# A change to a kernel

A Trainium2 kernel in Tile. Each change is traced through the code before it is run; then its result is given, and at the end why.

## The inputs

From the reference program:

~~~python
D_MODEL = 1024
BATCH = 1
SEQ = 2048
DEPTH = 1
CHUNK = 64
N_META = 16
N_MIXERS = 4
NORM_EPS = 1e-6
S5_GROUP = 16
S5_GROUPS = D_MODEL // S5_GROUP
S5_STATE = 64
S5_DT_MIN = 1e-3
S5_DT_MAX = 1e-1
RG_WIDTH = (4 * D_MODEL // 3) // 64 * 64
RG_BLOCKS = 16
RG_BLOCK = RG_WIDTH // RG_BLOCKS
RG_CONV = 4
RG_C = 8.0
SB_HEADS = 16
SB_HEAD_DIM = D_MODEL // SB_HEADS
SB_QBLOCK = 128
HG_HEADS = 8
HG_HEAD_DIM = D_MODEL // HG_HEADS
HG_BLOCK = math.gcd(CHUNK, N_META)
D_FF = (8 * D_MODEL // 3 + 127) // 128 * 128
FFN_CONV = 3
kernel_name = 'hybrid_streaming_encoder'
_first_inputs = setup_inputs
_narrow_inputs = setup_inputs
~~~

The reference program's inputs, by name, type and shape:

~~~text
x: float32 [1, 2048, 1024]
meta_tokens: float32 [16, 1024]
norm_mix: float32 [1, 1024]
norm_ffn: float32 [1, 1024]
s5_w_in: float32 [1, 1024, 1024]
s5_lam_re: float32 [1, 64, 64]
s5_lam_im: float32 [1, 64, 64]
s5_log_dt: float32 [1, 64]
s5_b_re: float32 [1, 64, 64, 16]
s5_b_im: float32 [1, 64, 64, 16]
s5_c_re: float32 [1, 64, 16, 64]
s5_c_im: float32 [1, 64, 16, 64]
s5_d: float32 [1, 1024]
s5_w_glu: float32 [1, 1024, 2048]
rg_w_in: float32 [0, 1024, 2688]
rg_conv_w: float32 [0, 4, 1344]
rg_conv_b: float32 [0, 1344]
rg_w_a: float32 [0, 16, 84, 84]
rg_b_a: float32 [0, 1344]
rg_w_i: float32 [0, 16, 84, 84]
rg_b_i: float32 [0, 1344]
rg_lambda: float32 [0, 1344]
rg_w_out: float32 [0, 1344, 1024]
sb_w_qkv: float32 [0, 1024, 3072]
sb_q_norm: float32 [0, 64]
sb_k_norm: float32 [0, 64]
sb_w_out: float32 [0, 1024, 1024]
hg_w_in: float32 [0, 1024, 4096]
hg_gamma: float32 [1, 1024]
hg_o_norm: float32 [0, 1024]
hg_w_out: float32 [0, 1024, 1024]
ffn_w_up: float32 [1, 1024, 5632]
ffn_conv_w: float32 [1, 3, 5632]
ffn_conv_b: float32 [1, 5632]
ffn_w_down: float32 [1, 2816, 1024]
~~~

## The kernel

This version passes the check below.

~~~python
import math
from contextlib import ExitStack
import concourse.bass as bass
import concourse.tile as tile
from concourse import mybir
from concourse.masks import make_identity
from concourse._compat import with_exitstack
F16 = mybir.dt.float16
F32 = mybir.dt.float32
AF = mybir.ActivationFunctionType
ALU = mybir.AluOpType
P = 128
D = 1024
DK = 8
T = 16
NCB = 8
G = 8
FF = 2816
NF = 22
EPS = 1e-6
WS = 16.0
YS = 0.25
GS = 64.0
AS = 1.0 / 16.0
def _split(v, bits):
    m, e = math.frexp(v)
    return math.ldexp(math.floor(m * 2.0 ** bits), e - bits)
TWO_PI = 2.0 * math.pi
CW1 = _split(TWO_PI, 10)
CW2 = _split(TWO_PI - CW1, 10)
CW3 = TWO_PI - CW1 - CW2
RND = 1.5 * 2.0 ** 23
PI_IN = 3.1415925
@with_exitstack
def tile_kernel(ctx: ExitStack, tc: tile.TileContext, x, meta, norm_mix, norm_ffn, w_in, lam_re, lam_im, log_dt,
                b_re, b_im, c_re, c_im, d_skip, w_glu, w_up, conv_w, conv_b, w_down, out):
    nc = tc.nc
    V, A, PE, PO, SY = nc.vector, nc.scalar, nc.tensor, nc.gpsimd, nc.sync
    x3 = x[0].rearrange("(k t) d -> t k d", t=T)
    o3 = out[0].rearrange("(k t) d -> t k d", t=T)
    const = ctx.enter_context(tc.tile_pool(name="const", bufs=1))
    dram = ctx.enter_context(tc.tile_pool(name="dram", bufs=1, space=bass.MemoryType.DRAM))
    ident = const.tile([P, P], F32, name="ident")
    make_identity(nc, ident)
    mhalf = const.tile([P, 1], F32, name="mhalf")
    V.memset(mhalf, -0.5)
    gains = const.tile([P, 16], F32, name="gains")
    cwt = const.tile([P, 4, 44], F32, name="cwt")
    yd = dram.tile([T, P, D], F32, name="yd")
    ymd = dram.tile([P, 2, NCB], F32, name="ymd")
    h1d = dram.tile([T, P, D], F32, name="h1d")
    wud = dram.tile([44, P, DK, 2, P], F16, name="wud")
    wdd = dram.tile([NF, P, 2, D], F16, name="wdd")
    def rstd_of(pool, ss, n, nm):
        ms = pool.tile([P, 1], F32, tag="ms", name=f"ms{nm}")
        PO.tensor_scalar(ms[:n], ss[:n], 1.0 / D, EPS, op0=ALU.mult, op1=ALU.add)
        r = pool.tile([P, 1], F32, tag="rs", name=f"rs{nm}")
        PO.tensor_tensor(r[:n], ms[:n], mhalf[:n], op=ALU.pow)
        return r
    def mm3(ps, sh, sl, mh, ml, first, last):
        PE.matmul(out=ps, lhsT=sh, rhs=mh, start=first, stop=False)
        PE.matmul(out=ps, lhsT=sh, rhs=ml, start=False, stop=False)
        PE.matmul(out=ps, lhsT=sl, rhs=mh, start=False, stop=last)
    with ExitStack() as c2:
        big = c2.enter_context(tc.tile_pool(name="big", bufs=1))
        ld = c2.enter_context(tc.tile_pool(name="ld", bufs=2))
        s5 = c2.enter_context(tc.tile_pool(name="s5", bufs=1))
        ps_u = c2.enter_context(tc.tile_pool(name="ps_u", bufs=2, space=bass.MemoryType.PSUM))
        ps_v = c2.enter_context(tc.tile_pool(name="ps_v", bufs=1, space=bass.MemoryType.PSUM))
        ps_t = c2.enter_context(tc.tile_pool(name="ps_t", bufs=2, space=bass.MemoryType.PSUM))
        ps_y = c2.enter_context(tc.tile_pool(name="ps_y", bufs=2, space=bass.MemoryType.PSUM))
        hnT = [big.tile([P, DK, T, P], F16, name=f"hnT{i}") for i in range(2)]
        hmT = [big.tile([P, DK, T], F16, name=f"hmT{i}") for i in range(2)]
        def load_x(r):
            n = P if r < T else T
            xt = ld.tile([P, D], F32, tag="xt", bufs=3, name=f"xt{r}")
            SY.dma_start(out=xt[:n], in_=x3[T - 1 - r] if r < T else meta)
            return xt
        def norm_a(r, xt):
            n = P if r < T else T
            lo = ld.tile([P, D], F16, tag="lo", name=f"lo{r}")
            ss = ld.tile([P, 1], F32, tag="ss", name=f"ss{r}")
            A.activation(lo[:n], xt[:n], AF.Square, accum_out=ss[:n])
            return lo, rstd_of(ld, ss, n, f"a{r}")
        def norm_b(r, xt, lo, rs):
            n = P if r < T else T
            hi = ld.tile([P, D], F16, tag="hi", name=f"hi{r}")
            A.activation(hi[:n], xt[:n], AF.Copy, scale=rs[:n])
            V.scalar_tensor_tensor(lo[:n], xt[:n], rs[:n], hi[:n], op0=ALU.mult, op1=ALU.subtract)
            for t, s in zip(hnT if r < T else hmT, (hi, lo)):
                SY.dma_start_transpose(out=t[:, :, r, :] if r < T else t, in_=s[:n])
        NG = NCB * G
        pre = s5.tile([P, NG, T + 1], F32, name="pre")
        pim = s5.tile([P, NG, T + 1], F32, name="pim")
        coef = s5.tile([P, 4, NG], F32, name="coef")
        asc = s5.tile([P, 7, 2, 32], F32, name="asc")
        sgn = const.tile([P, 1], F32, name="sgn")
        eye = const.tile([P, T], F32, name="eye")
        ddg = s5.tile([P, 16, T], F32, name="ddg")
        def setup():
            gst = ld.tile([16, P], F32, tag="gst", bufs=1, name="gst")
            SY.dma_start(out=gst[0:8], in_=norm_mix[0].rearrange("(a p) -> a p", p=P))
            SY.dma_start(out=gst[8:16], in_=norm_ffn[0].rearrange("(a p) -> a p", p=P))
            tg = ps_t.tile([P, 512], F32, tag="t", name="tg")
            PE.transpose(out=tg[:, 0:16], in_=gst, identity=ident[:16, :16])
            V.tensor_scalar(gains, tg[:, 0:16], WS, None, op0=ALU.mult)
            zero = ld.tile([P, 7 * T], F32, tag="zero", bufs=1, name="zero")
            V.memset(zero, 0.0)
            for i in range(2):
                A.dma_start(out=kd[i].rearrange("h g x -> (h g) x")[:, 0:7 * T], in_=zero)
        def params():
            V.memset(sgn[0:64], 1.0)
            V.memset(sgn[64:128], -1.0)
            lst = ld.tile([64, 2, 2, 64], F32, tag="lst", bufs=1, name="lst")
            for i, l in enumerate((lam_re, lam_im)):
                for c in range(2):
                    A.dma_start(out=lst[:, i, c], in_=l[0])
            ldt = ld.tile([64, 1], F32, tag="ldt", bufs=1, name="ldt")
            A.dma_start(out=ldt, in_=log_dt.rearrange("a g -> g a"))
            dcol = ld.tile([P, 16], F32, tag="dcol", bufs=1, name="dcol")
            V.memset(dcol, 0.0)
            for i in range(4):
                A.dma_start(out=dcol[32 * i:32 * i + 16],
                            in_=d_skip[0].rearrange("(cb i h) -> i h cb", i=4, h=16)[i])
            def tmp(nm):
                t = ld.tile([P, NG], F32, tag=f"q_{nm}", bufs=1, name=f"q_{nm}")
                return t
            ee, mag, n, s, hs, co, abm = (tmp(v) for v in ("ee", "mag", "n", "s", "hs", "co", "abm"))
            V.memset(ee, math.e)
            dt = ld.tile([64, 1], F32, tag="dt", bufs=1, name="dt")
            yield
            PO.tensor_tensor(dt, ee[:64, 0:1], ldt, op=ALU.pow)
            yield
            zst = ld.tile([64, 2, 2, 64], F32, tag="zst", bufs=1, name="zst")
            V.tensor_scalar(zst, lst, dt, None, op0=ALU.mult)
            yield
            lam = ld.tile([P, 4, NG], F32, tag="lam", bufs=1, name="lam")
            tl = ps_t.tile([P, 4, NG], F32, tag="t", name="tl")
            for j, src in enumerate((lst, zst)):
                for i in range(2):
                    PE.transpose(out=tl[:, 2 * j + i], in_=src[:, i].rearrange("g c p -> g (c p)"),
                                 identity=ident[:64, :64])
            V.tensor_copy(lam, tl)
            lr, li, z, an = (lam[:, i] for i in range(4))
            yield
            for i in range(8):
                PO.tensor_tensor(mag[:, 8 * i:8 * i + 8], ee[:, 8 * i:8 * i + 8], z[:, 8 * i:8 * i + 8], op=ALU.pow)
                if i % 2:
                    yield
            for i in range(4):
                V.tensor_copy(eye[32 * i:32 * i + 32], ident[32 * i:32 * i + 32, 32 * i:32 * i + 16])
            V.tensor_scalar(n, an, 1.0 / TWO_PI, RND, op0=ALU.mult, op1=ALU.add)
            V.tensor_tensor(ddg, dcol.unsqueeze(2).to_broadcast([P, 16, T]),
                            eye.unsqueeze(1).to_broadcast([P, 16, T]), op=ALU.mult)
            V.tensor_scalar(n, n, -RND, None, op0=ALU.add)
            for cst in (CW1, CW2, CW3):
                V.scalar_tensor_tensor(an, n, -cst, an, op0=ALU.mult, op1=ALU.add)
            V.tensor_scalar(an, an, PI_IN, -PI_IN, op0=ALU.min, op1=ALU.max)
            yield
            A.activation(s, an, AF.Sin)
            A.activation(hs, an, AF.Sin, scale=0.5)
            den, t1, t2, cr, ci = (tmp(v) for v in ("den", "t1", "t2", "cr", "ci"))
            V.memset(pre[:, :, 0], 1.0)
            V.memset(pim[:, :, 0], 0.0)
            V.tensor_tensor(t1, lr, lr, op=ALU.mult)
            V.tensor_tensor(t2, li, li, op=ALU.mult)
            V.tensor_tensor(den, t1, t2, op=ALU.add)
            V.reciprocal(den, den)
            yield
            ar, ai = pre[:, :, 1], pim[:, :, 1]
            V.tensor_tensor(co, hs, hs, op=ALU.mult)
            V.tensor_scalar(co, co, -2.0, 1.0, op0=ALU.mult, op1=ALU.add)
            V.tensor_tensor(ai, mag, s, op=ALU.mult)
            V.tensor_tensor(ar, mag, co, op=ALU.mult)
            V.tensor_scalar(abm, ar, -1.0, None, op0=ALU.add)
            yield
            V.tensor_tensor(t1, abm, lr, op=ALU.mult)
            V.tensor_tensor(t2, ai, li, op=ALU.mult)
            V.tensor_tensor(s, ai, lr, op=ALU.mult)
            V.tensor_tensor(co, abm, li, op=ALU.mult)
            V.tensor_tensor(t1, t1, t2, op=ALU.add)
            V.tensor_tensor(s, s, co, op=ALU.subtract)
            V.tensor_tensor(cr, t1, den, op=ALU.mult)
            V.tensor_tensor(ci, s, den, op=ALU.mult)
            V.tensor_copy(coef[:, 0], cr)
            V.tensor_scalar(coef[:, 1], ci, sgn, -1.0, op0=ALU.mult, op1=ALU.mult)
            V.tensor_scalar(coef[:, 2], cr, sgn, -1.0, op0=ALU.mult, op1=ALU.mult)
            V.tensor_copy(coef[:, 3], ci)
            yield
            m = 1
            while m < T:
                a_ = slice(1, m + 1)
                b_ = slice(m + 1, 2 * m + 1)
                sh = [P, NG, m]
                cr_, ci_ = (t[:, :, m:m + 1].to_broadcast(sh) for t in (pre, pim))
                w = [s5.tile([P, 2, NG, 8], F32, tag="wit", bufs=2, name=f"pw{m}_{i}") for i in range(2)]
                w = [w[i // 2][:, i % 2] for i in range(4)]
                V.tensor_tensor(w[0][:, :, :m], pre[:, :, a_], cr_, op=ALU.mult)
                V.tensor_tensor(w[1][:, :, :m], pim[:, :, a_], ci_, op=ALU.mult)
                V.tensor_tensor(w[2][:, :, :m], pre[:, :, a_], ci_, op=ALU.mult)
                V.tensor_tensor(w[3][:, :, :m], pim[:, :, a_], cr_, op=ALU.mult)
                V.tensor_tensor(pre[:, :, b_], w[0][:, :, :m], w[1][:, :, :m], op=ALU.subtract)
                V.tensor_tensor(pim[:, :, b_], w[2][:, :, :m], w[3][:, :, :m], op=ALU.add)
                m *= 2
                yield
            ta = ps_t.tile([P, 512], F32, tag="t", name="ta")
            for i, t in enumerate((pre, pim)):
                for e in range(2):
                    PE.matmul(out=ta[64 * e:64 * e + 64, 32 * i:32 * i + 32], lhsT=ident[:, 0:64],
                              rhs=t.rearrange("p (q e) t -> p e q t", e=2)[:, e, :, T], start=True, stop=True)
            V.tensor_copy(asc[:, 0].rearrange("p a b -> p (a b)"), ta[:, 0:64])
            yield
            for l in range(6):
                r0, i0 = asc[:, l, 0], asc[:, l, 1]
                t3 = ld.tile([P, 32], F32, tag="t3", bufs=1, name=f"t3_{l}")
                t4 = ld.tile([P, 32], F32, tag="t4", bufs=1, name=f"t4_{l}")
                V.tensor_tensor(t3, r0, r0, op=ALU.mult)
                V.tensor_tensor(t4, i0, i0, op=ALU.mult)
                V.scalar_tensor_tensor(asc[:, l + 1, 1], r0, 2.0, i0, op0=ALU.mult, op1=ALU.mult)
                V.tensor_tensor(asc[:, l + 1, 0], t3, t4, op=ALU.subtract)
                if l % 2:
                    yield
        kd = [dram.tile([T, G, 23 * T], F32, name=f"kd{i}") for i in range(2)]
        ud = [dram.tile([T, P, P + 1], F32, name=f"ud{i}") for i in range(3)]
        wv = w_in[0].rearrange("(dk p) n -> p dk n", p=P)
        wt, U = {}, {}
        def load_win(cb):
            st = ld.tile([P, DK, P], F32, tag="wst", bufs=1, name=f"wst{cb}")
            SY.dma_start(out=st, in_=wv[:, :, cb * P:(cb + 1) * P])
            return st
        def split_win(cb, st):
            ws = []
            for i in range(2):
                t = ld.tile([P, DK, 16, 8], F16, tag=f"win{i}", bufs=3, name=f"win{i}_{cb}")
                ws.append(t)
            for dk in range(DK):
                src = st[:, dk].rearrange("p (g h) -> p h g", h=16)
                A.activation(ws[0][:, dk], src, AF.Copy, scale=gains[:, dk:dk + 1])
                V.scalar_tensor_tensor(ws[1][:, dk], src, gains[:, dk:dk + 1], ws[0][:, dk], op0=ALU.mult,
                                       op1=ALU.subtract)
            wt[cb] = [t.rearrange("p dk h g -> p dk (h g)") for t in ws]
        um = {}
        def emit_u_meta(cb):
            wh, wl = wt[cb]
            ps = ps_u.tile([P, T], F32, tag="u", name=f"um{cb}")
            for dk in range(DK):
                mm3(ps, wh[:, dk], wl[:, dk], hmT[0][:, dk], hmT[1][:, dk], dk == 0, dk == DK - 1)
            t = s5.tile([P, T], F32, tag="um", bufs=3, name=f"ums{cb}")
            A.activation(t, ps, AF.Copy, scale=1.0 / WS)
            um[cb] = t
        done = set()
        def emit_u(cb, q):
            wh, wl = wt[cb]
            ps = ps_u.tile([P, 4, P], F32, tag="u", name=f"u{cb}_{q}")
            for dk in range(DK):
                mm3(ps, wh[:, dk], wl[:, dk], hnT[0][:, dk, 4 * q:4 * q + 4], hnT[1][:, dk, 4 * q:4 * q + 4],
                    dk == 0, dk == DK - 1)
            us = s5.tile([P, 4, P + 1], F32, tag="us", bufs=2, name=f"us{cb}_{q}")
            A.activation(us[:, :, 1:P + 1], ps, AF.Copy, scale=1.0 / WS)
            for i in range(4):
                r = 4 * q + i
                V.tensor_copy(us[:, i, 0:1], um[cb][:, T - 1 - r:T - r])
            SY.dma_start(out=ud[cb % 3][4 * q:4 * q + 4].rearrange("r c k -> c r k"), in_=us)
            done.add((cb, q))
        def load_u(cb):
            U[cb] = s5.tile([P, 2, G, P + 1], F32, tag="U", bufs=2, name=f"U{cb}")
            for f in range(2):
                SY.dma_start(out=U[cb][:, f], in_=ud[cb % 3][8 * f:8 * f + 8].rearrange(
                    "r (h g) k -> (r h) g k", g=G))
        Win, CA, Toep, Bb, Z, S, WI, CS, KS = {}, {}, {}, {}, {}, {}, {}, {}, {}
        def load_bc(cb):
            gs = slice(G * cb, G * cb + G)
            xs = []
            for i in range(2):
                t = s5.tile([P, G, T], F32, tag=f"X{i}", name=f"X{i}_{cb}")
                for c, b in enumerate((b_re, b_im) if i == 0 else (b_im, b_re)):
                    SY.dma_start(out=t[64 * c:64 * c + 64], in_=b[0, gs].rearrange("g p h -> p g h"))
                xs.append(t)
            ct = s5.tile([P, 3, 64], F32, tag="ct", name=f"ct{cb}")
            for i, cc in enumerate((c_re, c_im, c_re)):
                SY.dma_start(out=ct[:, i], in_=cc[0, gs].rearrange("g h p -> (g h) p"))
            return xs, ct
        def gen_b(cb, xs):
            gs = slice(G * cb, G * cb + G)
            cf = [coef[:, i, gs].unsqueeze(2).to_broadcast([P, G, T]) for i in range(4)]
            bb = s5.tile([P, G + 1, T], F32, tag="bb", name=f"bb{cb}")
            bs = s5.tile([P, G, T], F32, tag="bs", name=f"bs{cb}")
            t1 = s5.tile([P, G, T], F32, tag="bt1", name=f"bt1_{cb}")
            t2 = s5.tile([P, G, T], F32, tag="bt2", name=f"bt2_{cb}")
            V.memset(bb[:, G], 0.0)
            V.tensor_tensor(t1, xs[0], cf[0], op=ALU.mult)
            V.tensor_tensor(t2, xs[1], cf[1], op=ALU.mult)
            yield
            V.tensor_tensor(bb[:, 0:G], t1, t2, op=ALU.add)
            yield
            V.tensor_tensor(t1, xs[1], cf[2], op=ALU.mult)
            V.tensor_tensor(t2, xs[0], cf[3], op=ALU.mult)
            yield
            V.tensor_tensor(bs, t1, t2, op=ALU.subtract)
            yield
            Bb[cb] = bb
            WI[cb] = []
            sh = [P, G, 8, T]
            for f in range(2):
                wit = s5.tile([P, G, 8, T], F32, tag="wit", bufs=2, name=f"wit{cb}_{f}")
                tm = s5.tile([P, G, 8, T], F32, tag="tmp", name=f"wtm{cb}_{f}")
                ts_ = slice(8 * f, 8 * f + 8)
                V.tensor_tensor(wit, pre[:, gs, ts_].unsqueeze(3).to_broadcast(sh),
                                bb[:, 0:G].unsqueeze(2).to_broadcast(sh), op=ALU.mult)
                yield
                V.tensor_tensor(tm, pim[:, gs, ts_].unsqueeze(3).to_broadcast(sh),
                                bs.unsqueeze(2).to_broadcast(sh), op=ALU.mult)
                yield
                V.tensor_tensor(wit, wit, tm, op=ALU.add)
                WI[cb].append(wit)
                yield
        def transp(cb, ct):
            win = s5.tile([P, 2, G, P], F32, tag="Win", name=f"Win{cb}")
            for f in range(2):
                for gq in range(2):
                    pt = ps_t.tile([P, 4, P], F32, tag="t", name=f"wt{cb}_{f}_{gq}")
                    for i in range(4):
                        PE.transpose(out=pt[:, i], in_=WI[cb][f][:, 4 * gq + i].rearrange("p a b -> p (a b)"),
                                     identity=ident)
                    A.copy(win[:, f, 4 * gq:4 * gq + 4], pt)
            Win[cb] = win
            pc = ps_t.tile([P, 2, P], F32, tag="t", name=f"pc{cb}")
            for i in range(2):
                PE.transpose(out=pc[:, i], in_=ct[:, i:i + 2].rearrange("p a b -> p (a b)"), identity=ident)
            cs = s5.tile([P, 2, G, T], F32, tag="cs", name=f"cs{cb}")
            A.activation(cs[:, 0].rearrange("p a b -> p (a b)"), pc[:, 0], AF.Copy, scale=sgn)
            A.activation(cs[:, 1].rearrange("p a b -> p (a b)"), pc[:, 1], AF.Copy, scale=-1.0)
            CS[cb] = cs
        def gen_c(cb):
            cs = CS[cb]
            ca = s5.tile([P, G, T + 1, T], F32, tag="CA", name=f"CA{cb}")
            sh = [P, 4, T + 1, T]
            for gh in range(2):
                g4 = slice(4 * gh, 4 * gh + 4)
                gg = slice(G * cb + 4 * gh, G * cb + 4 * gh + 4)
                tm = s5.tile([P, 4, T + 1, T], F32, tag="tmp", name=f"ctm{cb}_{gh}")
                V.tensor_tensor(ca[:, g4], pre[:, gg].unsqueeze(3).to_broadcast(sh),
                                cs[:, 0, g4].unsqueeze(2).to_broadcast(sh), op=ALU.mult)
                V.tensor_tensor(tm, pim[:, gg].unsqueeze(3).to_broadcast(sh),
                                cs[:, 1, g4].unsqueeze(2).to_broadcast(sh), op=ALU.mult)
                V.tensor_tensor(ca[:, g4], ca[:, g4], tm, op=ALU.add)
            CA[cb] = ca
        def emit_k(cb):
            ca = CA[cb]
            kp = ps_t.tile([P, 2, 256], F32, tag="t", name=f"kp{cb}")
            bf = Bb[cb].rearrange("p g h -> p (g h)")
            for b in range(2):
                for i in range(4):
                    g = 4 * b + i
                    PE.matmul(out=kp[32 * i:32 * i + 32, b], lhsT=bf[:, 16 * g:16 * g + 32],
                              rhs=ca[:, g, 0:T].rearrange("p a b -> p (a b)"), start=True, stop=True)
            ks = s5.tile([P, 2, 256], F32, tag="ks", name=f"ks{cb}")
            A.copy(ks[:, :, T:256], kp[:, :, T:256])
            V.tensor_tensor(ks[:, :, 0:T], kp[:, :, 0:T], ddg[:, 2 * cb:2 * cb + 2], op=ALU.add)
            k_ = kd[cb % 2]
            for i in range(4):
                SY.dma_start(out=k_.rearrange("h (b i) x -> i h b x", i=4)[i, :, :, 7 * T:],
                             in_=ks[32 * i:32 * i + 16])
            tp = s5.tile([P, G, 256], F32, tag="Toep", name=f"Toep{cb}")
            for r in range(8):
                SY.dma_start(out=tp[16 * r:16 * r + 16], in_=k_[:, :, 16 * r:16 * r + 256])
            Toep[cb] = tp
        def emit_v(cb):
            vp = ps_v.tile([P, 4, 2, P], F32, tag="v", name=f"vp{cb}")
            s = s5.tile([P, 4, 2, P], F32, tag="S", name=f"S{cb}")
            for q in range(4):
                for c in range(2):
                    for f in range(2):
                        for e in range(2):
                            g = 2 * q + e
                            PE.matmul(out=vp[64 * e:64 * e + 64, q, c], lhsT=Win[cb][:, f, g, 64 * c:64 * c + 64],
                                      rhs=U[cb][:, f, g, 0:P], start=(f == 0), stop=(f == 1))
                if q % 2:
                    A.copy(s[:, q - 1:q + 1].rearrange("p a b c -> p (a b c)"),
                           vp[:, q - 1:q + 1].rearrange("p a b c -> p (a b c)"))
            S[cb] = s
        def cstep(cb, l, dst, src, n, nm):
            s = S[cb]
            sh = [P, 4, 2, n]
            fr, fi = (asc[:, l, i, 4 * cb:4 * cb + 4].unsqueeze(2).unsqueeze(3).to_broadcast(sh) for i in range(2))
            ta = s5.tile([P, 4, 2, 64], F32, tag="sta", name=f"sta{nm}")
            tb = s5.tile([P, 4, 2, 64], F32, tag="stb", name=f"stb{nm}")
            V.tensor_tensor(ta[:, :, :, :n], s[:, :, :, src], fr, op=ALU.mult)
            V.tensor_tensor(tb[:, :, :, :n], s[:, :, :, src], fi, op=ALU.mult)
            yield
            V.tensor_tensor(s[:, :, :, dst], s[:, :, :, dst], ta[:, :, :, :n], op=ALU.add)
            yield
            V.tensor_tensor(s[:, :, 0, dst], s[:, :, 0, dst], tb[:, :, 1, :n], op=ALU.subtract)
            V.tensor_tensor(s[:, :, 1, dst], s[:, :, 1, dst], tb[:, :, 0, :n], op=ALU.add)
            yield
        def scan(cb):
            for l in range(3):
                st = 1 << l
                n = P // (2 * st)
                yield from cstep(cb, l, slice(2 * st - 1, P, 2 * st), slice(st - 1, P - st, 2 * st), n, f"{cb}u{l}")
            for k in range(4):
                dd = 1 << k
                n = 16 - dd
                yield from cstep(cb, 3 + k, slice(8 * dd + 7, P, 8), slice(7, P - 8 * dd, 8), n, f"{cb}k{k}")
            for l in (2, 1, 0):
                st = 1 << l
                n = P // (2 * st) - 1
                yield from cstep(cb, l, slice(3 * st - 1, P, 2 * st), slice(2 * st - 1, P - st, 2 * st), n,
                                 f"{cb}d{l}")
        def emit_z(cb):
            z = s5.tile([P, G, P], F32, tag="Z", name=f"Z{cb}")
            for c in range(2):
                for e in range(2):
                    SY.dma_start(out=z.rearrange("p (q e) k -> p e q k", e=2)[64 * c:64 * c + 64, e],
                                 in_=S[cb][64 * e:64 * e + 64, :, c])
            Z[cb] = z
        def emit_y(cb):
            u, tp, ca, z = U[cb], Toep[cb], CA[cb], Z[cb]
            mp = ps_y.tile([P, 2], F32, tag="y", name=f"mp{cb}")
            for b in range(2):
                for f in range(2):
                    c0 = 224 if f == 0 else 96
                    for i in range(4):
                        g = 4 * b + i
                        PE.matmul(out=mp[32 * i:32 * i + 32, b:b + 1], lhsT=tp[:, g, c0:c0 + 32],
                                  rhs=u[:, 1 - f, g, 0:1], start=(f == 0), stop=(f == 1))
            mf = s5.tile([P, 2], F32, tag="mf", name=f"mf{cb}")
            A.activation(mf, mp, AF.Gelu_apprx_tanh)
            SY.dma_start(out=ymd[:, :, cb], in_=mf)
            yf = s5.tile([P, T, G, T], F32, tag="yf", name=f"yf{cb}")
            for gp in range(4):
                yp = ps_y.tile([P, 2, 256], F32, tag="y", name=f"yp{cb}_{gp}")
                for i in range(2):
                    g = 2 * gp + i
                    PE.matmul(out=yp[:, i], lhsT=u[:, 1, g, 1:P + 1], rhs=tp[:, g], start=True, stop=False)
                    PE.matmul(out=yp[:, i, P:256], lhsT=u[:, 0, g, 1:P + 1], rhs=tp[:, g, 0:P], start=False, stop=False)
                    PE.matmul(out=yp[:, i], lhsT=z[:, g], rhs=ca[:, g, 1:T + 1].rearrange("p a b -> p (a b)"),
                              start=False, stop=True)
                A.activation(yf[:, :, 2 * gp:2 * gp + 2].rearrange("p t g h -> p g t h"),
                             yp.rearrange("p g (t h) -> p g t h", h=T), AF.Gelu_apprx_tanh)
            SY.dma_start(out=yd[0:T, :, cb * P:(cb + 1) * P].rearrange("t k c -> k t c"),
                         in_=yf.rearrange("p t g h -> p t (g h)"))
        def drive(*gens):
            gens = list(gens)
            while gens:
                for g in list(gens):
                    if next(g, 0) == 0:
                        gens.remove(g)
        with tc.manual_schedule():
            par = params()
            next(par)
            seq = [T] + list(range(T))
            xt, na = {}, {}
            for r in seq[:3]:
                xt[r] = load_x(r)
                if r == 0:
                    ws = {0: load_win(0)}
            setup()
            next(par)
            na[T] = norm_a(T, xt[T])
            for i, r in enumerate(seq):
                if i + 1 < len(seq):
                    r1 = seq[i + 1]
                    na[r1] = norm_a(r1, xt[r1])
                norm_b(r, xt.pop(r), *na.pop(r))
                if i + 3 < len(seq):
                    xt[seq[i + 3]] = load_x(seq[i + 3])
                if r == 0:
                    split_win(0, ws.pop(0))
                    ws[1] = load_win(1)
                    bc = load_bc(0)
                    emit_u_meta(0)
                if r == 2:
                    split_win(1, ws.pop(1))
                    ws[2] = load_win(2)
                    emit_u_meta(1)
                if r == 5:
                    split_win(2, ws.pop(2))
                    emit_u_meta(2)
                next(par, 0)
                if r % 2:
                    next(par, 0)
                if r == 13:
                    drive(par)
                    drive(gen_b(0, bc[0]))
                if r == 14:
                    transp(0, bc[1])
                for cq in {3: ((0, 0), (1, 0)), 7: ((2, 0), (0, 1), (1, 1)), 11: ((2, 1), (0, 2), (1, 2)),
                           15: ((0, 3), (1, 3))}.get(r, ()):
                    emit_u(*cq)
            ws3 = load_win(3)
            split_win(3, ws3)
            emit_u_meta(3)
            load_u(0)
            quads = [(cb, q) for cb in range(2, NCB) for q in range(4) if (cb, q) not in done]
            takes = [3, 3, 3, 3, 3, 4, 3, 0]
            wn = 4
            for p in range(NCB):
                take = quads[:takes[p]]
                quads = quads[takes[p]:]
                if p + 1 < NCB:
                    bcn = load_bc(p + 1)
                    if all((p + 1, q) in done for q in range(4)):
                        load_u(p + 1)
                if wn < NCB:
                    wsn = load_win(wn)
                emit_v(p)
                gen_c(p)
                if take:
                    emit_u(*take[0])
                emit_k(p)
                sc = scan(p)
                gb = gen_b(p + 1, bcn[0]) if p + 1 < NCB else iter(())
                drive(sc, gb)
                for cq in take[1:]:
                    emit_u(*cq)
                    if p + 1 < NCB and p + 1 not in U and all((p + 1, q) in done for q in range(4)):
                        load_u(p + 1)
                if wn < NCB:
                    split_win(wn, wsn)
                    emit_u_meta(wn)
                    wn += 1
                emit_z(p)
                if p + 1 < NCB:
                    transp(p + 1, bcn[1])
                    if p + 1 not in U:
                        load_u(p + 1)
                emit_y(p)
        cst = ld.tile([44, 4, P], F32, tag="cst", bufs=1, name="cst")
        for i in range(3):
            A.dma_start(out=cst[:, i], in_=conv_w[0, i].rearrange("(a p) -> a p", p=P))
        A.dma_start(out=cst[:, 3], in_=conv_b[0].rearrange("(a p) -> a p", p=P))
        tcv = ps_t.tile([P, 4, 44], F32, tag="t", name="tcv")
        for i in range(4):
            PE.transpose(out=tcv[:, i], in_=cst[:, i], identity=ident[:44, :44])
        V.tensor_scalar(cwt[:, 0:3], tcv[:, 0:3], 1.0 / WS, None, op0=ALU.mult)
        V.tensor_copy(cwt[:, 3], tcv[:, 3])
    act_ctx = ctx.enter_context(tc.tile_pool(name="hn2", bufs=1))
    h2T = [act_ctx.tile([P, DK, T, P], F16, name=f"h2T{i}") for i in range(2)]
    m2T = [act_ctx.tile([P, DK, T], F16, name=f"m2T{i}") for i in range(2)]
    with ExitStack() as c3:
        gw = c3.enter_context(tc.tile_pool(name="gw", bufs=1))
        gp = c3.enter_context(tc.tile_pool(name="gp", bufs=2))
        ps = c3.enter_context(tc.tile_pool(name="psg", bufs=8, space=bass.MemoryType.PSUM))
        wg = [gw.tile([P, DK, 2 * D], F16, name=f"wg{i}") for i in range(2)]
        for dk in range(DK):
            for hh in range(2):
                cs_ = slice(D * hh, D * hh + D)
                st = gp.tile([P, D], F32, tag="wst", bufs=2, name=f"gst{dk}_{hh}")
                SY.dma_start(out=st, in_=w_glu[0, dk * P:(dk + 1) * P, cs_])
                A.activation(wg[0][:, dk, cs_], st, AF.Copy, scale=GS)
                V.scalar_tensor_tensor(wg[1][:, dk, cs_], st, GS, wg[0][:, dk, cs_], op0=ALU.mult, op1=ALU.subtract)
        def glu(t):
            n = P if t < T else 2
            nt = P if t < T else 16
            yT = [gp.tile([P, DK, P], F16, tag=f"yT{i}", name=f"yT{i}_{t}") for i in range(2)]
            if t < T:
                yt = gp.tile([P, D], F32, tag="yt", bufs=1, name=f"yt{t}")
                SY.dma_start(out=yt[:n], in_=yd[t, 0:n])
                yh = [gp.tile([P, D], F16, tag=f"yh{i}", bufs=1, name=f"yh{i}_{t}") for i in range(2)]
                A.activation(yh[0][:n], yt[:n], AF.Copy, scale=YS)
                V.scalar_tensor_tensor(yh[1][:n], yt[:n], YS, yh[0][:n], op0=ALU.mult, op1=ALU.subtract)
                for i in range(2):
                    SY.dma_start_transpose(out=yT[i][:, :, 0:nt], in_=yh[i][0:nt])
            else:
                yt = gp.tile([P, 2, DK], F32, tag="yt", bufs=1, name=f"yt{t}")
                for b in range(2):
                    for tt in range(2):
                        SY.dma_start(out=yt[64 * b:64 * b + 64, tt],
                                     in_=ymd.rearrange("(i t h) b cb -> b t i h cb", t=2, h=16)[b, tt])
                ytr = yt.rearrange("p t c -> p c t")
                A.activation(yT[0][:, :, 0:2], ytr, AF.Copy, scale=YS)
                V.scalar_tensor_tensor(yT[1][:, :, 0:2], ytr, YS, yT[0][:, :, 0:2], op0=ALU.mult, op1=ALU.subtract)
            xt = gp.tile([P, D], F32, tag="x2", bufs=1, name=f"x2_{t}")
            SY.dma_start(out=xt[:n], in_=x3[t] if t < T else meta[14:16])
            pt = [ps.tile([P, 512], F32, tag="g", name=f"g{t}_{i}") for i in range(4)]
            for dk in range(DK):
                for (s, m) in ((0, 0), (0, 1), (1, 0)):
                    for o in range(4):
                        PE.matmul(out=pt[o][:n], lhsT=yT[s][:, dk, 0:n], rhs=wg[m][:, dk, 512 * o:512 * o + 512],
                                  start=(dk == 0 and s + m == 0), stop=(dk == DK - 1 and s == 1))
            sg = gp.tile([P, D], F32, tag="sg", bufs=1, name=f"sg{t}")
            h1 = gp.tile([P, D], F32, tag="h1", name=f"h1_{t}")
            for o in range(2):
                cs_ = slice(512 * o, 512 * o + 512)
                A.activation(sg[:n, cs_], pt[2 + o][:n], AF.Sigmoid, scale=1.0 / (GS * YS))
                V.scalar_tensor_tensor(sg[:n, cs_], pt[o][:n], 1.0 / (GS * YS), sg[:n, cs_], op0=ALU.mult, op1=ALU.mult)
                V.tensor_tensor(h1[:n, cs_], sg[:n, cs_], xt[:n, cs_], op=ALU.add)
            if t < T:
                SY.dma_start(out=h1d[t], in_=h1)
            ss = gp.tile([P, 1], F32, tag="ss", name=f"ss2_{t}")
            hi = gp.tile([P, D], F16, tag="hi", name=f"hi2_{t}")
            lo = gp.tile([P, D], F16, tag="lo", name=f"lo2_{t}")
            if t == T:
                V.memset(hi[0:16], 0.0)
                V.memset(lo[0:16], 0.0)
            A.activation(sg[:n], h1[:n], AF.Square, accum_out=ss[:n])
            rs = rstd_of(gp, ss, n, f"b{t}")
            A.activation(hi[:n], h1[:n], AF.Copy, scale=rs[:n])
            V.scalar_tensor_tensor(lo[:n], h1[:n], rs[:n], hi[:n], op0=ALU.mult, op1=ALU.subtract)
            for d_, s_ in zip(h2T if t < T else m2T, (hi, lo)):
                SY.dma_start_transpose(out=d_[:, :, t, :] if t < T else d_, in_=s_[:nt])
        def split_up(i):
            dk, qt = divmod(i, 4)
            w = 2 * FF // 4
            st = gp.tile([P, w], F32, tag="wus", name=f"wus{i}")
            A.dma_start(out=st, in_=w_up[0, dk * P:(dk + 1) * P, w * qt:w * qt + w])
            g = gains[:, 8 + dk:9 + dk]
            hi = gp.tile([P, w], F16, tag="wuh", name=f"wuh{i}")
            lo = gp.tile([P, w], F16, tag="wul", name=f"wul{i}")
            A.activation(hi, st, AF.Copy, scale=g)
            V.scalar_tensor_tensor(lo, st, g, hi, op0=ALU.mult, op1=ALU.subtract)
            for j, t in enumerate((hi, lo)):
                A.dma_start(out=wud[11 * qt:11 * qt + 11, :, dk, j].rearrange("c p n -> p c n"),
                            in_=t.rearrange("p (c n) -> p c n", n=P))
        def split_down(f):
            st = gp.tile([P, D], F32, tag="wus", name=f"wds{f}")
            A.dma_start(out=st, in_=w_down[0, f * P:(f + 1) * P])
            t = gp.tile([P, 2, D], F16, tag="wdh", bufs=1, name=f"wdh{f}")
            A.activation(t[:, 0], st, AF.Copy, scale=GS)
            V.scalar_tensor_tensor(t[:, 1], st, GS, t[:, 0], op0=ALU.mult, op1=ALU.subtract)
            A.dma_start(out=wdd[f], in_=t)
        glu(T)
        work = [(split_up, i) for i in range(32)] + [(split_down, i) for i in range(NF)]
        for t in range(T):
            glu(t)
            for fn, i in work[4 * t:4 * t + 4]:
                fn(i)
    fa = ctx.enter_context(tc.tile_pool(name="fa", bufs=1))
    fp = ctx.enter_context(tc.tile_pool(name="fp", bufs=2))
    ps = ctx.enter_context(tc.tile_pool(name="psf", bufs=8, space=bass.MemoryType.PSUM))
    act = [fa.tile([P, NF, T, 64], F16, name=f"act{i}") for i in range(2)]
    halo = fa.tile([P, 44, 2], F32, name="halo")
    for kb in range(2):
        for f in range(NF):
            ys = []
            for ab in range(2):
                c = f + NF * ab
                w = fp.tile([P, DK, 2, P], F16, tag=f"wu{ab}", name=f"wu{kb}_{c}")
                SY.dma_start(out=w, in_=wud[c])
                hu = fp.tile([P, 18, 64], F32, tag=f"hu{ab}", bufs=1, name=f"hu{kb}_{c}")
                if kb == 0:
                    pm = ps.tile([P, 2], F32, tag="f", name=f"pm{c}")
                    for dk in range(DK):
                        mm3(pm, w[:, dk, 0], w[:, dk, 1], m2T[0][:, dk, 0:2], m2T[1][:, dk, 0:2], dk == 0, dk == DK - 1)
                    A.copy(hu[:, 0:2, 0], pm)
                else:
                    V.tensor_copy(hu[:, 0:2, 0], halo[:, c])
                pu = []
                for hf in range(2):
                    pp = ps.tile([P, 8, 64], F32, tag="f", name=f"pu{kb}_{c}_{hf}")
                    js, ks_ = slice(8 * hf, 8 * hf + 8), slice(64 * kb, 64 * kb + 64)
                    for dk in range(DK):
                        mm3(pp, w[:, dk, 0], w[:, dk, 1], h2T[0][:, dk, js, ks_], h2T[1][:, dk, js, ks_], dk == 0,
                            dk == DK - 1)
                    A.copy(hu[:, 2 + 8 * hf:10 + 8 * hf], pp)
                    pu.append(pp)
                A.copy(hu[:, 0:2, 1:64], hu[:, 16:18, 0:63])
                if kb == 0:
                    V.tensor_copy(halo[:, c], hu[:, 16:18, 63])
                y = fp.tile([P, T, 64], F32, tag=f"y{ab}", bufs=1, name=f"y{kb}_{c}")
                for hf in range(2):
                    o = slice(8 * hf, 8 * hf + 8)
                    A.activation(y[:, o], pu[hf], AF.Identity, bias=cwt[:, 3, c:c + 1], scale=cwt[:, 2, c:c + 1])
                V.scalar_tensor_tensor(y, hu[:, 1:17], cwt[:, 1, c:c + 1], y, op0=ALU.mult, op1=ALU.add)
                V.scalar_tensor_tensor(y, hu[:, 0:16], cwt[:, 0, c:c + 1], y, op0=ALU.mult, op1=ALU.add)
                ys.append(y)
            A.activation(ys[0], ys[0], AF.Silu)
            V.scalar_tensor_tensor(ys[1], ys[0], AS, ys[1], op0=ALU.mult, op1=ALU.mult)
            A.copy(act[0][:, f], ys[1])
            V.tensor_tensor(act[1][:, f], ys[1], act[0][:, f], op=ALU.subtract)
        for r in range(2):
            po = [ps.tile([P, 512], F32, tag="f", name=f"po{kb}_{r}_{i}") for i in range(8)]
            for f in range(NF):
                w = fp.tile([P, 2, D], F16, tag="wd", bufs=3, name=f"wd{kb}_{r}_{f}")
                SY.dma_start(out=w, in_=wdd[f])
                for t4 in range(4):
                    js = slice(8 * r + 2 * t4, 8 * r + 2 * t4 + 2)
                    a0, a1 = (act[i][:, f, js].rearrange("p a b -> p (a b)") for i in range(2))
                    for n2 in range(2):
                        cs_ = slice(512 * n2, 512 * n2 + 512)
                        mm3(po[2 * t4 + n2], a0, a1, w[:, 0, cs_], w[:, 1, cs_], f == 0, f == NF - 1)
            for t4 in range(4):
                j0 = 8 * r + 2 * t4
                hr = fp.tile([P, D], F32, tag="hr", name=f"hr{kb}_{r}_{t4}")
                for jj in range(2):
                    SY.dma_start(out=hr[64 * jj:64 * jj + 64], in_=h1d[j0 + jj, 64 * kb:64 * kb + 64])
                for n2 in range(2):
                    cs_ = slice(512 * n2, 512 * n2 + 512)
                    V.scalar_tensor_tensor(hr[:, cs_], po[2 * t4 + n2], 1.0 / (GS * AS), hr[:, cs_], op0=ALU.mult,
                                           op1=ALU.add)
                for jj in range(2):
                    SY.dma_start(out=o3[j0 + jj, 64 * kb:64 * kb + 64], in_=hr[64 * jj:64 * jj + 64])
_INS = ['x', 'meta_tokens', 'norm_mix', 'norm_ffn', 's5_w_in', 's5_lam_re', 's5_lam_im', 's5_log_dt', 's5_b_re',
        's5_b_im', 's5_c_re', 's5_c_im', 's5_d', 's5_w_glu', 'ffn_w_up', 'ffn_conv_w', 'ffn_conv_b', 'ffn_w_down']
_OUTS = [((1, 2048, 1024), 'float32')]
def kernel(**inputs):
    import numpy as _np
    import concourse.bacc as _bacc
    import concourse.tile as _tile
    from concourse import mybir as _mybir
    from concourse.bass_utils import run_bass_kernel_spmd as _run
    nc = _bacc.Bacc("TRN2", target_bir_lowering=False, num_devices=1)
    arrays, args = {}, []
    for name in _INS:
        a = _np.ascontiguousarray(inputs[name])
        arrays[f"in_{name}_dram"] = a
        args.append(nc.dram_tensor(f"in_{name}_dram", a.shape, _mybir.dt.from_np(a.dtype), kind="ExternalInput").ap())
    for i, (shape, dtype) in enumerate(_OUTS):
        dt = _mybir.dt.from_np(_np.dtype(dtype))
        args.append(nc.dram_tensor(f"out_{i}_dram", shape, dt, kind="ExternalOutput").ap())
    with _tile.TileContext(nc) as tc:
        tile_kernel(tc, *args)
    r = _run(nc, [arrays], core_ids=[0])
    got = tuple(r.results[0][f"out_{i}_dram"] for i in range(len(_OUTS)))
    return got[0]
~~~

## The check

Each version is built for the chip and then run in the instruction-level simulator with its race detector on. The run must end, and the outputs must be finite and agree with the reference within bounds. A version can fail by a data race, a semaphore race, a deadlock, NaN or inf, wrong values, a read of memory that it has not written, or a refusal by the build. The simulator fills memory that was never written with NaN and refuses most reads of bytes that still belong to an earlier tile. Tile gives a tile its slot at its first write; tiles of one tag take their slots in the order in which the code first writes them, while other ready work may be reordered; a deadlock over slots is found when the kernel is built.

## Change 1, to the kernel above

~~~diff
--- before.py
+++ after.py
@@ -71,24 +71,27 @@
         ps_y = c2.enter_context(tc.tile_pool(name="ps_y", bufs=2, space=bass.MemoryType.PSUM))
         hnT = [big.tile([P, DK, T, P], F16, name=f"hnT{i}") for i in range(2)]
         hmT = [big.tile([P, DK, T], F16, name=f"hmT{i}") for i in range(2)]
+        xtags = ("S", "Z", "CA", "CA")
+        hl = s5.tile([P, 2, 2, D], F16, tag="yf", name="hl")
+        junk = s5.tile([P, D], F32, tag="Toep", name="junk")
         def load_x(r):
             n = P if r < T else T
-            xt = ld.tile([P, D], F32, tag="xt", bufs=3, name=f"xt{r}")
+            tag = xtags[(r + 1) % 17 % 4]
+            xt = s5.tile([P, D], F32, tag=tag, bufs=2 if tag == "CA" else 1, name=f"xt{r}")
             SY.dma_start(out=xt[:n], in_=x3[T - 1 - r] if r < T else meta)
             return xt
         def norm_a(r, xt):
             n = P if r < T else T
-            lo = ld.tile([P, D], F16, tag="lo", name=f"lo{r}")
             ss = ld.tile([P, 1], F32, tag="ss", name=f"ss{r}")
-            A.activation(lo[:n], xt[:n], AF.Square, accum_out=ss[:n])
-            return lo, rstd_of(ld, ss, n, f"a{r}")
-        def norm_b(r, xt, lo, rs):
+            A.activation(junk[:n], xt[:n], AF.Square, accum_out=ss[:n])
+            return rstd_of(ld, ss, n, f"a{r}")
+        def norm_b(r, xt, rs):
             n = P if r < T else T
-            hi = ld.tile([P, D], F16, tag="hi", name=f"hi{r}")
-            A.activation(hi[:n], xt[:n], AF.Copy, scale=rs[:n])
-            V.scalar_tensor_tensor(lo[:n], xt[:n], rs[:n], hi[:n], op0=ALU.mult, op1=ALU.subtract)
+            hi, lo = hl[:n, r % 2, 0], hl[:n, r % 2, 1]
+            A.activation(hi, xt[:n], AF.Copy, scale=rs[:n])
+            V.scalar_tensor_tensor(lo, xt[:n], rs[:n], hi, op0=ALU.mult, op1=ALU.subtract)
             for t, s in zip(hnT if r < T else hmT, (hi, lo)):
-                SY.dma_start_transpose(out=t[:, :, r, :] if r < T else t, in_=s[:n])
+                SY.dma_start_transpose(out=t[:, :, r, :] if r < T else t, in_=s)
         NG = NCB * G
         pre = s5.tile([P, NG, T + 1], F32, name="pre")
         pim = s5.tile([P, NG, T + 1], F32, name="pim")
@@ -107,7 +110,7 @@
             zero = ld.tile([P, 7 * T], F32, tag="zero", bufs=1, name="zero")
             V.memset(zero, 0.0)
             for i in range(2):
-                A.dma_start(out=kd[i].rearrange("h g x -> (h g) x")[:, 0:7 * T], in_=zero)
+                SY.dma_start(out=kd[i].rearrange("h g x -> (h g) x")[:, 0:7 * T], in_=zero)
         def params():
             V.memset(sgn[0:64], 1.0)
             V.memset(sgn[64:128], -1.0)
@@ -117,11 +120,6 @@
                     A.dma_start(out=lst[:, i, c], in_=l[0])
             ldt = ld.tile([64, 1], F32, tag="ldt", bufs=1, name="ldt")
             A.dma_start(out=ldt, in_=log_dt.rearrange("a g -> g a"))
-            dcol = ld.tile([P, 16], F32, tag="dcol", bufs=1, name="dcol")
-            V.memset(dcol, 0.0)
-            for i in range(4):
-                A.dma_start(out=dcol[32 * i:32 * i + 16],
-                            in_=d_skip[0].rearrange("(cb i h) -> i h cb", i=4, h=16)[i])
             def tmp(nm):
                 t = ld.tile([P, NG], F32, tag=f"q_{nm}", bufs=1, name=f"q_{nm}")
                 return t
@@ -142,6 +140,11 @@
                                  identity=ident[:64, :64])
             V.tensor_copy(lam, tl)
             lr, li, z, an = (lam[:, i] for i in range(4))
+            dcol = ld.tile([P, 16], F32, tag="dcol", bufs=1, name="dcol")
+            V.memset(dcol, 0.0)
+            for i in range(4):
+                SY.dma_start(out=dcol[32 * i:32 * i + 16],
+                             in_=d_skip[0].rearrange("(cb i h) -> i h cb", i=4, h=16)[i])
             yield
             for i in range(8):
                 PO.tensor_tensor(mag[:, 8 * i:8 * i + 8], ee[:, 8 * i:8 * i + 8], z[:, 8 * i:8 * i + 8], op=ALU.pow)
@@ -242,24 +245,25 @@
         um = {}
         def emit_u_meta(cb):
             wh, wl = wt[cb]
-            ps = ps_u.tile([P, T], F32, tag="u", name=f"um{cb}")
+            ps = ps_t.tile([P, T], F32, tag="t", name=f"um{cb}")
             for dk in range(DK):
                 mm3(ps, wh[:, dk], wl[:, dk], hmT[0][:, dk], hmT[1][:, dk], dk == 0, dk == DK - 1)
             t = s5.tile([P, T], F32, tag="um", bufs=3, name=f"ums{cb}")
-            A.activation(t, ps, AF.Copy, scale=1.0 / WS)
+            A.activation(t, ps[:, ::-1], AF.Copy, scale=1.0 / WS)
             um[cb] = t
         done = set()
+        ups = {}
         def emit_u(cb, q):
             wh, wl = wt[cb]
             ps = ps_u.tile([P, 4, P], F32, tag="u", name=f"u{cb}_{q}")
             for dk in range(DK):
                 mm3(ps, wh[:, dk], wl[:, dk], hnT[0][:, dk, 4 * q:4 * q + 4], hnT[1][:, dk, 4 * q:4 * q + 4],
                     dk == 0, dk == DK - 1)
+            ups[cb, q] = ps
+        def evict_u(cb, q):
             us = s5.tile([P, 4, P + 1], F32, tag="us", bufs=2, name=f"us{cb}_{q}")
-            A.activation(us[:, :, 1:P + 1], ps, AF.Copy, scale=1.0 / WS)
-            for i in range(4):
-                r = 4 * q + i
-                V.tensor_copy(us[:, i, 0:1], um[cb][:, T - 1 - r:T - r])
+            PO.tensor_copy(us[:, :, 0:1], um[cb][:, 4 * q:4 * q + 4].unsqueeze(2))
+            A.activation(us[:, :, 1:P + 1], ups.pop((cb, q)), AF.Copy, scale=1.0 / WS)
             SY.dma_start(out=ud[cb % 3][4 * q:4 * q + 4].rearrange("r c k -> c r k"), in_=us)
             done.add((cb, q))
         def load_u(cb):
@@ -333,7 +337,7 @@
             CS[cb] = cs
         def gen_c(cb):
             cs = CS[cb]
-            ca = s5.tile([P, G, T + 1, T], F32, tag="CA", name=f"CA{cb}")
+            ca = s5.tile([P, G, T + 1, T], F32, tag="CA", bufs=2, name=f"CA{cb}")
             sh = [P, 4, T + 1, T]
             for gh in range(2):
                 g4 = slice(4 * gh, 4 * gh + 4)
@@ -414,7 +418,7 @@
                     SY.dma_start(out=z.rearrange("p (q e) k -> p e q k", e=2)[64 * c:64 * c + 64, e],
                                  in_=S[cb][64 * e:64 * e + 64, :, c])
             Z[cb] = z
-        def emit_y(cb):
+        def emit_y(cb, mid=None):
             u, tp, ca, z = U[cb], Toep[cb], CA[cb], Z[cb]
             mp = ps_y.tile([P, 2], F32, tag="y", name=f"mp{cb}")
             for b in range(2):
@@ -429,6 +433,8 @@
             SY.dma_start(out=ymd[:, :, cb], in_=mf)
             yf = s5.tile([P, T, G, T], F32, tag="yf", name=f"yf{cb}")
             for gp in range(4):
+                if gp == 2 and mid:
+                    mid()
                 yp = ps_y.tile([P, 2, 256], F32, tag="y", name=f"yp{cb}_{gp}")
                 for i in range(2):
                     g = 2 * gp + i
@@ -448,27 +454,30 @@
                         gens.remove(g)
         with tc.manual_schedule():
             par = params()
-            next(par)
             seq = [T] + list(range(T))
             xt, na = {}, {}
-            for r in seq[:3]:
+            for r in seq[:2]:
                 xt[r] = load_x(r)
-                if r == 0:
-                    ws = {0: load_win(0)}
+            ws = {0: load_win(0)}
+            next(par)
+            for r in seq[2:4]:
+                xt[r] = load_x(r)
+            next(par)
             setup()
-            next(par)
             na[T] = norm_a(T, xt[T])
+            plan = {3: ["m00"], 4: ["m10"], 5: ["e00"], 6: ["e10", "m20"], 7: ["m01"], 8: ["e20", "m11"],
+                    9: ["e01"], 10: ["e11", "m21"], 11: ["m02"], 12: ["e21", "m12"], 13: ["e02"], 14: ["e12"],
+                    15: ["m03", "m13", "e03", "e13"]}
             for i, r in enumerate(seq):
                 if i + 1 < len(seq):
                     r1 = seq[i + 1]
                     na[r1] = norm_a(r1, xt[r1])
-                norm_b(r, xt.pop(r), *na.pop(r))
-                if i + 3 < len(seq):
-                    xt[seq[i + 3]] = load_x(seq[i + 3])
+                norm_b(r, xt.pop(r), na.pop(r))
+                if i + 4 < len(seq):
+                    xt[seq[i + 4]] = load_x(seq[i + 4])
                 if r == 0:
                     split_win(0, ws.pop(0))
                     ws[1] = load_win(1)
-                    bc = load_bc(0)
                     emit_u_meta(0)
                 if r == 2:
                     split_win(1, ws.pop(1))
@@ -477,6 +486,7 @@
                 if r == 5:
                     split_win(2, ws.pop(2))
                     emit_u_meta(2)
+                    bc = load_bc(0)
                 next(par, 0)
                 if r % 2:
                     next(par, 0)
@@ -485,19 +495,23 @@
                     drive(gen_b(0, bc[0]))
                 if r == 14:
                     transp(0, bc[1])
-                for cq in {3: ((0, 0), (1, 0)), 7: ((2, 0), (0, 1), (1, 1)), 11: ((2, 1), (0, 2), (1, 2)),
-                           15: ((0, 3), (1, 3))}.get(r, ()):
-                    emit_u(*cq)
-            ws3 = load_win(3)
-            split_win(3, ws3)
+                for e in plan.get(r, ()):
+                    (emit_u if e[0] == "m" else evict_u)(int(e[1]), int(e[2]))
+            gen_c(0)
+            load_u(0)
+            ws[3] = load_win(3)
+            split_win(3, ws.pop(3))
             emit_u_meta(3)
-            load_u(0)
             quads = [(cb, q) for cb in range(2, NCB) for q in range(4) if (cb, q) not in done]
             takes = [3, 3, 3, 3, 3, 4, 3, 0]
             wn = 4
             for p in range(NCB):
                 take = quads[:takes[p]]
                 quads = quads[takes[p]:]
+                def after(cq):
+                    evict_u(*cq)
+                    if p + 1 < NCB and p + 1 not in U and all((p + 1, q) in done for q in range(4)):
+                        load_u(p + 1)
                 if p + 1 < NCB:
                     bcn = load_bc(p + 1)
                     if all((p + 1, q) in done for q in range(4)):
@@ -505,27 +519,22 @@
                 if wn < NCB:
                     wsn = load_win(wn)
                 emit_v(p)
-                gen_c(p)
-                if take:
-                    emit_u(*take[0])
                 emit_k(p)
-                sc = scan(p)
-                gb = gen_b(p + 1, bcn[0]) if p + 1 < NCB else iter(())
-                drive(sc, gb)
-                for cq in take[1:]:
+                for cq in take:
                     emit_u(*cq)
-                    if p + 1 < NCB and p + 1 not in U and all((p + 1, q) in done for q in range(4)):
-                        load_u(p + 1)
+                    after(cq)
+                drive(scan(p))
+                emit_z(p)
+                if p + 1 < NCB:
+                    drive(gen_b(p + 1, bcn[0]))
+                    emit_y(p, lambda: transp(p + 1, bcn[1]))
+                    gen_c(p + 1)
+                else:
+                    emit_y(p)
                 if wn < NCB:
                     split_win(wn, wsn)
                     emit_u_meta(wn)
                     wn += 1
-                emit_z(p)
-                if p + 1 < NCB:
-                    transp(p + 1, bcn[1])
-                    if p + 1 not in U:
-                        load_u(p + 1)
-                emit_y(p)
         cst = ld.tile([44, 4, P], F32, tag="cst", bufs=1, name="cst")
         for i in range(3):
             A.dma_start(out=cst[:, i], in_=conv_w[0, i].rearrange("(a p) -> a p", p=P))
~~~

### Trace

1. The diff in order.
 - `load_x`: `xt` moves from `ld` (3 slots) to `s5` tags S, Z, CA, CA. One `hl` tile under tag `yf` replaces `hi`/`lo`. One `junk` tile under tag `Toep` takes the Square output.
 - `setup`: the `kd` zero fill moves from the A queue to SY.
 - `params`: `dcol`, its memset and its DMAs move after the `lam` copy and onto SY.
 - `emit_u_meta`: PSUM from `ps_t` tag `t`, evicted through `ps[:, ::-1]`.
 - `emit_u` is split into matmuls and `evict_u`. Column 0 of `us` is written by one GpSimd copy.
 - `gen_c`: tag CA gets 2 slots. `emit_y` gains a `mid` call.
 - Driver: four preloaded `xt`, a `plan` table, `gen_c(0)` before the p loop, `scan` and `gen_b` run in sequence, `transp(p+1)` inside `emit_y(p)`, and the fallback `load_u` removed.

2. Space. Tag CA grows by one slot, 8*17*16*4 = 8704 bytes. Removed are `xt` 12288, `lo` 4096 and `hi` 4096. `hl` is 2*2*1024*2 = 8192 bytes, equal to `yf` (16*8*16*4). `junk` is 4096 under `Toep`'s 8192; `xt` is 4096, equal to S and Z. SBUF use falls. PSUM stays at `u` 2 banks, `v` 4096 bytes = 2, `t` 2, `y` 2: eight.

3. Does an `xt` evict a live one? `xtags[(r + 1) % 17 % 4]`: r=16 gives S, 0 gives Z, 1 and 2 give CA, 3 gives S, and so on to r=15, S. The trip at position i runs `norm_b(r, ...)` and then `load_x(seq[i + 4])`, which takes the slot that the tile of this trip leaves. Each `norm_a` of that tile ran one trip earlier. First trip: r=16 frees S, r=3 takes it. Middle: r=7 (S) is followed by the load of r=11 (S). Last: r=11 frees S for r=15. For the two CA slots the order 1, 2, 5, 6, ... releases oldest first. Every release precedes the next first write in program order, so no cycle arises here.

4. Do the borrowed tags clash with their later owners? The last S user, `xt15`, is read in `norm_b(15)`; `S0` is written in `emit_v(0)`. The last Z user is r=12. The last CA users are r=13 and 14, both read before `gen_c(0)`. `hl` is last read by the r=15 transposes, and `yf0` comes in `emit_y(0)`. `junk` is last written in `norm_a(15)`, and `Toep0` comes in `emit_k(0)`. All are in the right order.

5. Is `hl` reused too soon? r=16 and r=0 both give `r % 2` = 0, so r=0 overwrites what the r=16 transposes read. It is one tracked tile with overlapping accesses, so Tile makes the ACT and VectorE writes wait for those DMAs. That costs time only. For r=16, `n` is 16 and all 16 rows are written before `dma_start_transpose(..., in_=s)`. The row is 1024 fp16 and the partition count is a multiple of 16, as the Trainium skill's DMA page requires for the transpose.

6. Moved `params` lines. Two `next(par)` still precede the loop: the first stops before the `dt` pow and the second after it. `dcol` is now written in the fourth segment, before its yield; `ddg` reads it in the fifth or later, after the mag loop. The memset covers all 128 partitions before the DMA pieces. `kd` exists when `setup()` is called, and its zero columns 0:112 are read no earlier than `emit_k(0)`; the DRAM tile carries the dependency. `gains` is written in `setup()` and first used by `split_win(0)` at r=0. `bc` is set at r=5 and used at r=13.

7. Is the reversed meta column right? Before, row r took `um[:, T-1-r]`. Now `um[:, j]` holds column 15-j, and `um[cb][:, 4 * q:4 * q + 4]` supplies r = 4q+i from column 15-r. For q=0, i=0 that is column 15; for q=3, i=3 it is column 0. The values agree. Is a reversed PSUM read legal? It starts at element 15 with step -1, still one bank, fp32 aligned. The Trainium skill treats an access pattern as start plus steps, and its VectorE page names step -1 as ordinary; ScalarE is given no contrary rule. The slicing follows NumPy indexing. Some uncertainty remains, but no printed line refuses it.

8. The GpSimd copy: input `um` and output `us` are both SBUF, shapes [128,4,1] on both sides, so the Trainium skill's ban on GpSimd in PSUM does not apply. ACT then writes columns 1..128, disjoint bytes of the same tile. The store reads all 129 columns after both writers.

9. `ps_u` has two slots. Running `plan`: m00, m10 (2 open), e00, e10 (0), m20, m01 (2), e20, m11 (2), e01, e11 (0), m21, m02 (2), e21, m12 (2), e02, e12 (0), m03, m13 (2), e03, e13 (0). A third is never asked for. Inputs: m00 at r=3 needs rows 0..3, done by `norm_b(3)`; m03 at r=15 needs 12..15. m10 at r=4 follows `split_win(1)` at r=2; m20 at r=6 follows `split_win(2)` at r=5. Later each `emit_u` is evicted at once.

10. Rotations of `um` and `win` (3 slots). Remaining quads are (2,2) through (7,3), 22 in all, and `takes` sums to 22. p=0 takes (2,2),(2,3),(3,0); p=1 (3,1..3); p=2 (4,0..2); p=3 (4,3),(5,0),(5,1); p=4 (5,2),(5,3),(6,0); p=5 (6,1..3),(7,0); p=6 (7,1..3). Splits 4, 5, 6, 7 come at the ends of p=0..3 and reuse slots of cb 1, 2, 3, 4, whose last uses are r=15, p=0, p=1 and p=3 mid. Slot 0 goes to cb 3 after e03. Quad (4,0) at p=2 follows split 4 at p=0; (7,0) at p=5 follows split 7 at p=3. All hold.

11. Does the removed `load_u` fallback leave a hole? U1 loads at the start of p=0, U2 at p=1, U3 at p=2. U4, U5, U6 and U7 load in `after` at (4,3), (5,3), (6,3) and (7,3) in p=3..6. Each precedes `emit_v(p+1)`, and the slot of U(p-1) was released by `emit_y(p-1)`. `ud[cb % 3]` for cb=3 is first rewritten in p=0, after `load_u(0)`; cb=4 at p=2, after U1 loaded. None is missed.

12. Reordered generators. `gen_b(p+1)` overwrites `bb` after `emit_k(p)` read it, and `wit` after `transp(p)`. `transp(p+1)` inside `emit_y(p)` overwrites `Win` after `emit_v(p)`, and `cs` after `gen_c(p)`; its PSUM is tag `t` while `emit_y` uses `y`, so it takes no slot from `yp`. `gen_c(p+1)` uses the second CA slot. `emit_k(p+1)` and `emit_y(p+1)` find `ca` written. The lambda runs at once, so `p` is current. At p=7 `mid` is None and no `gen_b` runs.

13. Weighing. No fault was found: every slot is released by an instruction earlier in program order, and every byte read has a writer before it. The riskiest new access is `A.activation(t, ps[:, ::-1], ...)`; it is closed by the index match with `um[cb][:, 4 * q:4 * q + 4]`, save for the builder's acceptance of the negative step. The version is expected to pass.

Verdict before the run: it passes the check (chance of passing: 85 in 100).

### Result

The version passed the check.

## Why change 1 passed

A near version deadlocked:

~~~text
DeadlockException: Deadlock detected!
Tile um2_453 (needed by I-454, InstMatmult from kernel.py::61) is waiting for a slot of tag 'u' of pool 'ps_u' (bufs=2); all of that tag's slots are held by u0_0_348, u1_0_398.
If the tiles on a line above must be live at the same time, raise bufs= for their tag or give some of them another tag.
  line 721, in kernel: with _tile.TileContext(nc) as tc:
~~~

From that version to this one:

~~~diff
--- before.py
+++ after.py
@@ -246,5 +246,5 @@
         def emit_u_meta(cb):
             wh, wl = wt[cb]
-            ps = ps_u.tile([P, T], F32, tag="u", name=f"um{cb}")
+            ps = ps_t.tile([P, T], F32, tag="t", name=f"um{cb}")
             for dk in range(DK):
                 mm3(ps, wh[:, dk], wl[:, dk], hmT[0][:, dk], hmT[1][:, dk], dk == 0, dk == DK - 1)
~~~

The easiest place to break is tag `u` of `ps_u`, which has two slots. The split into `emit_u` and `evict_u` keeps a tile live across trips: `plan` issues `m00` at r=3, `m10` at r=4 and `e00` only at r=5. In the r=5 trip, `if r == 5:` calls `emit_u_meta(2)` before the `plan` loop reaches `e00`, so both slots are held at that moment.

With `ps_u.tile([P, T], F32, tag="u", ...)` the near version asks there for a third slot. Its message says so: `um2_453` waits while `u0_0_348` and `u1_0_398` hold the tag. The readers that would free them stand later in the program.

The version that passes writes `ps_t.tile([P, T], F32, tag="t", ...)`. Tag `t` is free at that point: `tg`, `tl`, `um0` and `um1` are each read by a VectorE or ScalarE instruction in the same call or generator segment that fills them, and `um2` likewise by `A.activation(t, ps[:, ::-1], ...)`. With the meta tiles gone, `plan` never has more than two `u` tiles open.

The rule is a slot count from the code, confirmed by the message: a tile needs a slot at its first write, and, with all slots of the tag held and the order fixed by `tc.manual_schedule()`, at least one holder's last access must not stand behind work that needs the new tile.

The trace in hindsight. The forecast was right. Step 9 decided it: its run of `plan` recounts exactly, two open `u` tiles at most, and it holds because step 1 noted that the meta matmuls now use `ps_t`. The trace stopped short of the point that mattered: it did not place `emit_u_meta(2)` at r=5 between `m10` and `e00`, did not say the move is what keeps the count at two, and counted tag `t` in banks (step 2) without listing its live tiles before the p loop. It named the `ps[:, ::-1]` read as the riskiest access instead. The result settles that doubt for the build and the simulator; the reversed read on a chip is not run.

To carry over. When a change splits filling a PSUM tile from evicting it, list every other user of that tag between the two calls, in issue order, and count live tiles against `bufs`.
